# A change to a kernel

A Trainium2 kernel in raw Bass. Each change is traced through the code before it is run; then its result is given, and at the end why.

## The inputs

From the reference program:

~~~python
D_MODEL = 1024
BATCH = 1
SEQ = 1024
DEPTH = 1
DEC_BATCH = 8
DEC_SEQ = 1
PAST_LEN = 1024
PAGE_SIZE = 128
D_RNN = D_MODEL
LRU_BLOCKS = 4
LRU_BW = D_RNN // LRU_BLOCKS
CONV_W = 4
LRU_C = 8.0
NSA_HEADS = 8
NSA_KV = 2
NSA_GRP = NSA_HEADS // NSA_KV
NSA_HD = 64
CMP_STRIDE = 16
CMP_LEN = 2 * CMP_STRIDE
CMP_HID = 2 * NSA_HD
SEL_BLK = 64
TOP_N = 16
WINDOW = 512
Q_BLOCK = 128
MEM_HEADS = 4
MEM_HD = 128
N_MEM = 256
REL_BUCKETS = 32
REL_MAX_DIST = 128
D_FF = -(-8 * D_MODEL // (3 * 256)) * 256
N_BRANCH = 3
EPS = 1e-6
NEG = -1e30
FORCE_SCORE = 1e6
SPLITS = (D_RNN, D_RNN, NSA_HEADS * NSA_HD, 3 * 2 * NSA_KV * NSA_HD, 3 * NSA_HEADS, MEM_HEADS * MEM_HD, N_BRANCH * D_MODEL)
N_IN = sum(SPLITS)
kernel_name = 'griffin_nsa_memory_hybrid_step'
~~~

The reference program's inputs, by name, type and shape:

~~~text
x_prompt: float32 [1, 1024, 1024]
x_sample: float32 [8, 1, 1024]
mem_prompt: float32 [1, 256, 1024]
cache_cmp_kv: float32 [1, 80, 128, 2, 2, 64]
cache_sel_kv: float32 [1, 80, 128, 2, 2, 64]
page_table: int32 [8, 8]
cache_win_kv: float32 [1, 8, 512, 2, 2, 64]
cache_mem_kv: float32 [1, 8, 256, 2, 4, 128]
state_lru_h: float32 [1, 8, 1024]
state_conv: float32 [1, 8, 3, 1024]
rel_bias: float32 [32, 8]
norm_mix: float32 [1, 1024]
w_in: float32 [1, 1024, 6936]
conv_w: float32 [1, 4, 1024]
conv_b: float32 [1, 1024]
w_lru_a: float32 [1, 4, 256, 256]
b_lru_a: float32 [1, 1024]
w_lru_i: float32 [1, 4, 256, 256]
b_lru_i: float32 [1, 1024]
lru_lambda: float32 [1, 1024]
g_nsa_q: float32 [1, 64]
g_nsa_k: float32 [1, 3, 64]
pe_cmp_k: float32 [1, 32, 64]
w_cmp_k1: float32 [1, 2048, 128]
w_cmp_k2: float32 [1, 128, 64]
pe_cmp_v: float32 [1, 32, 64]
w_cmp_v1: float32 [1, 2048, 128]
w_cmp_v2: float32 [1, 128, 64]
norm_mem: float32 [1, 1024]
w_mem_kv: float32 [1, 1024, 1024]
g_mem_q: float32 [1, 128]
g_mem_k: float32 [1, 128]
w_up_a: float32 [1, 1024, 1024]
w_up_b: float32 [1, 512, 1024]
w_up_m: float32 [1, 512, 1024]
w_o: float32 [1, 1024, 1024]
norm_ffn: float32 [1, 1024]
w_ffn_gate: float32 [1, 1024, 2816]
w_ffn_up: float32 [1, 1024, 2816]
w_ffn_down: float32 [1, 2816, 1024]
~~~

## The kernel

This version passes the check below. Parts that the changes do not touch are left out, as marked.

~~~python
from contextlib import ExitStack
import math
import numpy as np
import concourse.bass as bass
from concourse import mybir
F32 = mybir.dt.float32
F32R = mybir.dt.float32r
I32 = mybir.dt.int32
ACT = mybir.ActivationFunctionType
ALU = mybir.AluOpType
AX = mybir.AxisListType.X
P = 128
D = 1024
KT = D // P
NP_ = 1024
NS = 8
# ... lines 17 to 20 left out
G, R, HD = 2, 4, 64
MH = 4
QT = NP_ // P
PAGES = 8
NCMP = 63
NCK = 64
WIN = 512
FFG = 11
EPS = 1e-6
NEGV = -1e30
RLEN, RMAX = 512, 360
CU = 120
# ... lines 33 to 38 stand in the diff
def sb_of(nc, ctx, tag):
    return lambda name, shape, dt=F32: ctx.enter_context(nc.sbuf_tensor(f"{tag}_{name}", shape, dt))
def ps_of(nc, ctx, tag):
    return lambda name, shape: ctx.enter_context(nc.psum_tensor(f"{tag}_{name}", shape, F32))
PHASE_SEMS = {"last": [], "now": []}
# ... lines 44 to 46 left out
    def sem(name):
        s = ctx.enter_context(nc.semaphore(f"{tag}_{name}"))
        PHASE_SEMS["now"].append(s)
        return s
# ... lines 51 to 59 left out
def front(nc, d, per, h_hi, h_lo, ahead):
    NRAW, NW, NZ = 3, 3, 4
# ... lines 62 to 81 left out
    with ExitStack() as ctx:
        sb, sem = sb_of(nc, ctx, "fr"), sem_of(nc, ctx, "fr")
# ... lines 84 to 86 left out
        raw = sb("raw", [P, NRAW, KT, P])
        w_hi = sb("w_hi", [P, NW, KT, P], F32R)
        w_lo = sb("w_lo", [P, NW, KT, P], F32R)
# ... lines 90 to 99 left out
        w_in = [sem(f"w_in{s}") for s in range(NRAW)]
# ... lines 101 to 143 left out
        def _(sp):
            clear_last(sp)
            def w_load(w):
                if w >= NRAW:
                    sp.wait_ge(wlo_done, w - NRAW + 1)
                k, u = W[w]
                sp.dma_start(raw[:, w % NRAW], (d["w_in"] if k == "t" else d["w_mem"])[u]).then_inc(w_in[w % NRAW], 16)
# ... lines 151 to 173 left out
            w_load(0)
            x_load(0)
            sp.dma_start(per["vec"][:], d["vec"]).then_inc(vec_in, 16)
            w_load(1)
            for k in range(1, KT):
                x_load(k)
                if k == 4:
                    sp.dma_start(per["ones"][:], d["ones"]).then_inc(one_in, 16)
                    w_load(2)
# ... lines 183 to 191 left out
            for n in range(NI + 2):
                if n + 3 < len(W):
                    w_load(n + 3)
                if n == 5:
                    sp.dma_start(ahead["rel"][:], d["rel"]).then_inc(ahead_in, 16)
                    sp.dma_start(ahead["hot"][:], d["hot"]).then_inc(ahead_in, 16)
                    sp.dma_start(ahead["pt"][:], d["page_table"]).then_inc(ahead_in, 16)
                    sp.dma_start(ahead["nm"][:], d["nm_kc"]).then_inc(ahead_in, 16)
                if n in (7, 9):
                    kv = (n - 7) // 2
                    sp.dma_start(ahead["w1"][:, kv], d["w_c1"][kv]).then_inc(ahead_in, 16)
# ... lines 203 to 216 left out
        def _(pool):
            def w_low(w):
                pool.wait_ge(whi_done, w + 1)
                pool.tensor_tensor(w_lo[:, w % NW], raw[:, w % NRAW], w_hi[:, w % NW].bitcast(F32),
                                   ALU.subtract).then_inc(wlo_done, 1)
            pool.memset(graw[:], 0.0).then_inc(clr_done, 1)
            w_low(0)
            w_low(1)
            w_low(2)
            pool.wait_ge(ghi_done, 1)
            pool.tensor_tensor(gw[:, :, 32:32 + GC], graw[:, :, 32:32 + GC], gw[:, :, 0:GC].bitcast(F32),
                               ALU.subtract).then_inc(glo_done, 1)
            for w in range(3, len(W)):
                w_low(w)
        @block.scalar
        def _(act):
            def w_high(w):
                act.wait_ge(w_in[w % NRAW], 16 * (w // NRAW + 1))
                if w >= NW:
                    act.wait_ge(mm_done, pos[w - NW] + 1)
                act.activation(w_hi[:, w % NW], raw[:, w % NRAW], ACT.Copy).then_inc(whi_done, 1)
            def x_high(k):
                act.wait_ge(x_in[k], 16)
                act.activation(h_hi[:, k, 0:T], x[:, k, 0:T], ACT.Identity, scale=per["vec"][:, V_MIX + k:V_MIX + k + 1])
# ... lines 241 to 262 left out
            def turned(n):
# ... lines 264 to 267 left out
                if kind(n) == "tok":
                    act.activation(o_of(n)[:, 0:NP_].rearrange("p (b n) -> p b n", b=2), bank[:, 6:8, :],
                                   ACT.Copy).then_inc(t_done, 1)
                else:
                    act.activation(o_of(n), bank[:, 6, 0:NMEM], ACT.Copy).then_inc(t_done, 1)
# ... lines 273 to 286 left out
            act.activation(gw[:], graw[:], ACT.Copy).then_inc(ghi_done, 1)
            for n in range(2):
                act.wait_ge(mm_done, n + 1)
                act.activation(z_of(n).rearrange("p (c n) -> p c n", c=NCH), acc[n][:, :, 0:CW], ACT.Copy).then_inc(raw_ev, 1)
# ... lines 291 to 306 left out
        def _(pe):
# ... lines 308 to 340 left out
            def products(n, k):
                s = n % 2
                if kind(n) == "gate":
                    for p, h in enumerate((h_hi, h_lo)):
# ... lines 345 to 350 left out
                hi, lo = (hm_hi, hm_lo) if mem else (h_hi, h_lo)
                for p, (a, h) in enumerate(((w_hi, hi), (w_hi, lo), (w_lo, hi))):
# ... lines 353 to 390 left out
        def _(dve):
# ... lines 392 to 426 left out
            for k in range(KT):
                dve.wait_ge(xhi_done, k + 1)
                dve.scalar_tensor_tensor(h_lo[:, k, 0:T], x[:, k, 0:T], per["vec"][:, V_MIX + k:V_MIX + k + 1],
                                         h_hi[:, k, 0:T].bitcast(F32), ALU.mult, ALU.subtract)
                dve.scalar_tensor_tensor(hm_lo[:, k], x[:, k, T:XC], per["vec"][:, V_MEM + k:V_MEM + k + 1],
                                         hm_hi[:, k].bitcast(F32), ALU.mult, ALU.subtract).then_inc(xlo_done, 1)
# ... lines 433 to 443 left out
            for n in range(2):
                dve.wait_ge(raw_ev, n + 1)
                dve.tensor_tensor(z_of(n), z_of(n), rstd[:, 0:T], ALU.mult).then_inc(ev_done, 1)
            for n in range(2, NI):
# ... lines 448 to 462 stand in the diff
        lo = sb("lo", [P, 2, SEQ, NCK])
        hd = sb("hd", [P, 2, SEQ, NCK])
        kc = sb("kc", [P, SEQ * NCK])
        sq = sb("sq", [P, SEQ * NCK])
        vc = zc[0:NCK].rearrange("p k n -> p (k n)")[:, 0:SEQ * P].rearrange("p (s n) -> p s n", n=P)
        ps_lo = [ps(f"lo{s}", [P, NS, NCK]) for s in range(2)]
        ps_hi = [ps(f"hi{s}", [P, NS, NCK]) for s in range(2)]
        ps_pr = [ps(f"pr{s}", [P, 8, NCK]) for s in range(2)]
        ps_o = ps("o", [P, NS * NCK])
        ps_p = ps("p", [P, 8, NCK])
# ... lines 473 to 478 stand in the diff
                                                                 sem("c_out"))
        sq_done, ms_mm, rt_done, rc_done, kc_done = sem("sq_done"), sem("ms_mm"), sem("rt_done"), sem("rc_done"), sem("kc_done")
        block = ctx.enter_context(nc.Block())
        COMBOS = [(kv, g) for kv in range(2) for g in range(2)]
        CUTS = (0, 20, 42, NS * PAGES)
        def table(h):
            flat = lo[:].rearrange("p s b c -> p (s b c)")
            return f[:, h] if h < 4 else flat[:, (h - 4) * RLEN:(h - 3) * RLEN] if h < 6 else (kc, sq)[h - 6][:, 0:RLEN]
        def table_bank(h):
            return (ps_lo[0], ps_lo[1], ps_hi[0], ps_hi[1])[h % 4][:].rearrange("p b c -> p (b c)")
        def pages(eng, part, first, last):
            with eng.Fori(first, last) as i:
                page = eng.value_load(pt[0:1, bass.ds(i, 1)], min_val=0, max_val=d["cmp_pool"].shape[0] - 1)
                eng.dma_start(pool_x[:, bass.ds(i, 1), :].rearrange("p a n -> p (a n)"),
                              d["cmp_pool"][bass.ds(page, 1)].rearrange("a p n -> p (a n)")).then_inc(pg_in[part], 16)
# ... lines 494 to 499 stand in the diff
            sp.dma_start(zc[:, 0, :], d["z"][U_CMPK][:, 0:NP_]).then_inc(zc_in, 16)
            sp.dma_start(zc[:, 1, :], d["z"][U_CMPV][:, 0:NP_]).then_inc(zc_in, 16)
            for kv in range(2):
                sp.dma_start(w2[:, kv], d["w_c2"][kv]).then_inc(w_in, 16)
            pages(sp, 0, 0, 8)
            sp.wait_ge(zr_done, 2)
            for g in range(2):
                for s in range(2):
                    sp.dma_start(cp[s * HD:(s + 1) * HD, :, g].rearrange("p k a c -> p k (a c)"),
                                 zr[g * HD:(g + 1) * HD, :, s]).then_inc(cp_in, 16)
            for h in range(8):
# ... lines 511 to 516 stand in the diff
            sp.dma_start(d["vc"], vc).then_inc(c_out, 16)
            sp.wait_ge(c_out, 32)
            sp.wait_ge(f_out, 16 * 8)
        @block.vector
        def _(dve):
# ... lines 522 to 527 left out
            for kv in range(2):
                dve.tensor_copy(zr[:, kv].rearrange("p s (a c) -> p s a c", a=8),
# ... lines 530 to 536 left out
            for n, (kv, g) in enumerate(COMBOS):
                s = n % 2
                dve.wait_ge(lo_ev, 2 * n + 2)
                dve.tensor_tensor(hd[:, s, 0:NS, 0:NCMP], lo[:, s, 0:NS, 0:NCMP], ps_hi[s][:, :, 1:NCK], ALU.add).then_inc(sum_done, 1)
                dve.tensor_tensor(hd[:, s, NS, 0:NCMP], lo[:, s, NS, 0:NCMP], ps_pr[s][:, 1, 1:NCK], ALU.add).then_inc(sum_done, 1)
                if kv == 0:
                    if g == 1:
                        dve.wait_ge(o_mm, 2)
                        dve.tensor_copy(kc[:, 0:NS * NCK], ps_o[:]).then_inc(o_ev, 1)
                        dve.tensor_copy(kc[:, NS * NCK:], ps_p[:, 0, :]).then_inc(o_ev, 1)
# ... lines 547 to 549 left out
                        dve.scalar_tensor_tensor(kc[:], kc[:], nm[:, P + 1:P + 2], sq[:], ALU.mult, ALU.mult).then_inc(kc_done, 1)
                else:
                    dve.wait_ge(o_mm, n + 1)
                    dve.tensor_copy(vc[:, 0:NS, g * HD:(g + 1) * HD], ps_o[0:NCK, :].rearrange("p (b n) -> p b n", b=NS)).then_inc(o_ev, 1)
                    dve.tensor_copy(vc[:, NS, g * HD:(g + 1) * HD], ps_p[0:NCK, 0, :]).then_inc(o_ev, 1)
                    if n == 3:
                        dve.wait_ge(o_ev, 6)
        @block.scalar
        def _(act):
            pages(act, 1, CUTS[1], CUTS[2])
            act.wait_ge(pos_done, 1)
# ... lines 561 to 566 stand in the diff
                act.activation(lo[:, s, 0:NS], ps_lo[s][:], ACT.Identity, bias=pos[:, kv:kv + 1]).then_inc(lo_ev, 1)
                act.activation(lo[:, s, NS], ps_pr[s][:, 0], ACT.Identity, bias=pos[:, kv:kv + 1]).then_inc(lo_ev, 1)
                act.wait_ge(sum_done, 2 * n + 2)
                act.activation(hd[:, s, :, 0:NCMP], hd[:, s, :, 0:NCMP], ACT.Gelu_apprx_tanh).then_inc(act_done, 1)
                if n == 1:
# ... lines 572 to 574 left out
                    act.activation(sq[:, 0:NS * NCK], ps_o[:], ACT.Sqrt, bias=nm[:, P:P + 1])
                    act.activation(sq[:, NS * NCK:], ps_p[:, 0, :], ACT.Sqrt, bias=nm[:, P:P + 1]).then_inc(rt_done, 1)
        @block.tensor
        def _(pe):
            def table_product(h):
                if h >= 4:
                    pe.wait_ge(bias_ev, h - 3)
                pe.matmul(table_bank(h), rel[:, h, :], hot[:], start=True, stop=True).then_inc(bias_mm, 1)
            for h in range(4):
                table_product(h)
            for kv, v0 in enumerate((V_PEK, V_PEV)):
                for i in range(16):
                    mm = pe.matmul(ps_p[:, 0, kv:kv + 1], w1[:, kv, i, :], per["vec"][:, v0 + i:v0 + i + 1],
# ... lines 588 to 591 left out
            pe.wait_ge(cp_in, 64)
            def samples(n):
# ... lines 594 to 597 left out
                for half, o in ((0, ps_lo[s]), (1, ps_hi[s])):
                    for a in range(8):
                        c0 = ((kv * 2 + g) * 8 + a) * 8
                        mm = pe.matmul(o[:].rearrange("p b c -> p (b c)").rearrange("p (i c) -> p i c", c=8),
                                       w1[:, kv, half * 8 + a, :], pool_x[:, :, c0:c0 + 8], start=(a == 0), stop=(a == 7))
                mm.then_inc(mm_done, 1)
            def prompt(n):
# ... lines 605 to 608 left out
                for half in range(2):
                    for a in range(8):
                        pe.matmul(ps_pr[s][:, half, :], w1[:, kv, half * 8 + a, :], cp[:, kv, g, a, :],
                                  start=(a == 0), stop=(a == 7))
            def output(n):
# ... lines 614 to 621 left out
                else:
# ... lines 623 to 626 left out
                    for b in range(NS):
                        pe.matmul(ps_o[0:NCK, b * HD:(b + 1) * HD], hd[:, s, b], w2[:, 1, :], start=True, stop=True)
                    mm = pe.matmul(ps_p[0:NCK, 0, :], hd[:, s, NS], w2[:, 1, :], start=True, stop=True)
# ... lines 630 to 633 left out
            pe.wait_ge(w_in, 32)
# ... lines 635 to 642 left out
            pe.wait_ge(sq_done, 1)
            pe.wait_ge(o_ev, 2)
            pe.matmul(ps_o[:], nm[:, 0:P], sq[:, 0:NS * NCK], start=True, stop=True)
            pe.matmul(ps_p[:, 0, :], nm[:, 0:P], sq[:, NS * NCK:], start=True, stop=True).then_inc(ms_mm, 1)
            prompt(3)
# ... lines 648 to 653 stand in the diff
    HALF = [(g, br) for g in range(G) for br in ("sel", "win", "cmp")]
# ... lines 655 to 660 stand in the diff
    def at(J):
        b, j = J // NJ, J % NJ
        return b, b // 2, j // NH, HALF[j % NH]
    def tiles(J):
        _, qt, _, (_, br) = at(J)
# ... lines 666 to 668 left out
    def width(J):
        return NCMP if branch(J) == "cmp" else tiles(J)[1] * P
# ... lines 671 to 691 left out
    for n in range(NBLK):
# ... lines 693 to 701 left out
        assert unit_at[4 * n + 3] + 4 <= SIG[n] + 10
    q_at = {NJ * b + 8: (b + 1, 0) for b in range(NB - 1)}
    q_at.update({NJ * b + 2: (b, 1) for b in range(NB)})
    END = SIG[-1] + 19
    LAST = max(NST + 2, END)
    with ExitStack() as ctx:
        sb, ps, sem = sb_of(nc, ctx, "att"), ps_of(nc, ctx, "att"), sem_of(nc, ctx, "att")
# ... lines 709 to 733 stand in the diff
        q_raw = per["rstd"][:, T:XC].rearrange("p (g n) -> p g n", g=G)
        xc = sb("xc", [P, 2, T])
        ri = sb("ri", [P, 4, T])
        r, ig = ri[:, 0:2], ri[:, 2:4]
# ... lines 738 to 744 left out
        k_raw = [pr[:], xc[:, :, 0:NP_], ptr[:, 0, 0:G * NCK].rearrange("p (g n) -> p g n", g=G)]
# ... lines 746 to 750 left out
        f_in, f_out = [sem("f_in0"), sem("f_in1")], [sem(f"f_out{s}") for s in range(4)]
        f_hi, f_lo, f_mm, f_ev = (sem(x) for x in ("f_hi", "f_lo", "f_mm", "f_ev"))
# ... lines 753 to 774 left out
        def gate_use(n, e):
            t, which, half = e // 4, e // 2 % 2, e % 2
            return t, (wa, wi)[which], half * 512, 2 * which + t
        @block.sync
# ... lines 779 to 786 stand in the diff
                sp.wait_ge(f_ev, g + 1)
                sp.dma_start(d["z"][UNITS[u]][:, c * CW:(c + 1) * CW], zf[:, g % 4]).then_inc(f_out[g % 4], 16)
            def unit_stored(u):
                for g in range(3 * u, 3 * u + 3):
                    sp.wait_ge(f_out[g % 4], 16 * (g // 4 + 1))
            def q_load(b, s):
                if b + s:
                    sp.wait_ge(q_lo, 2 * b + s)
                src = d["zn"][2 + 2 * (b % 2) + s][:, (b // 2) * P:(b // 2 + 1) * P].rearrange("(g p) n -> p g n", g=G)
# ... lines 796 to 802 left out
            def recurrence(n, k, m):
                if k == 0:
# ... lines 805 to 809 left out
                    sp.dma_start(xp[:, :, CWD - 1:], d["z"][U_LX + 2 * n:U_LX + 2 * n + 2].rearrange("a p n -> p a n")).then_inc(xp_in, 16)
# ... lines 811 to 821 left out
                        unit_stored(u)
                    sp.wait_ge(b_done, 2 * n + 2)
                    sp.dma_start(e_[:], d["z"][U_LG + 2 * n:U_LG + 2 * n + 2].rearrange("a p n -> p a n")).then_inc(lg_in, 16)
                if m == 17:
# ... lines 826 to 833 stand in the diff
                src = keys[x]
                for half in range(2):
                    sp.dma_start(k_raw[x][half * HD:(half + 1) * HD], src.rearrange("(g p) n -> p g n", g=G)).then_inc(k_in, 16)
            sp.dma_start(near[:].rearrange("p g r n -> p (g r) n"),
                         bass.AP(d["dist"].tensor, RMAX - P, [[8 * RLEN - 1, P], [RLEN, 8], [1, 2 * P]])).then_inc(c_in, 16)
            sp.dma_start(strip, bass.AP(d["dist"].tensor, 16 * 40 - 505, [[8 * RLEN - 1, P], [RLEN, 8], [1, 384]])).then_inc(c_in, 16)
            w_load(2)
# ... lines 841 to 844 left out
            sp.dma_start(cmask[:], d["cmask"][:, 56:56 + NCMP]).then_inc(c_in, 16)
            w_load(3)
# ... lines 847 to 851 left out
            for J in range(LAST):
                b, j = J // NJ, J % NJ
                for u in range(NU):
                    if u >= 4 and unit_at[u - 4] + 2 == J or u == 4 and unit_at[0] + 2 < 0 and J == 0:
                        w_load(u)
# ... lines 857 to 880 left out
            sp.wait_ge(y_out, 32 * NBLK)
        @block.gpsimd
        def _(pool):
            pool.memset(cstrip[:, :, :, 0:24], 0.0).then_inc(m_done, 1)
# ... lines 885 to 897 stand in the diff
                    w_low(u)
            for J in range(NST):
                for u in range(2, NU):
                    if unit_at[u - 2] == J:
                        w_low(u)
# ... lines 903 to 908 left out
        def _(pe):
            def scores(J):
                b, qt, s, (g, br) = at(J)
                k0, n = tiles(J)[0], width(J)
                keys = {"sel": k_sel, "win": k_win, "cmp": k_cmp}[br]
# ... lines 914 to 922 left out
                for c in range(0, n, 512):
                    w = min(512, n - c) + (br == "cmp")
                    for p in range(2):
                        mm = pe.matmul(S[J % 2][:, c:c + w], q[:, s, p, g, :], keys[:, g, k0 * P + c:k0 * P + c + w],
# ... lines 927 to 953 left out
            def values(J):
# ... lines 955 to 959 left out
                for x in range(groups(J)):
                    vg = vgroup(J, x)
                    pe.wait_ge(s_te, tgroup[J, x] + 1)
                    for t in range(4 * x, min(4 * x + 4, nk)):
                        if br == "cmp":
                            lhs, rhs = ptr[0:NCMP, vg % 4, 0:P], v_cmp[0:NCMP, g * HD:(g + 1) * HD]
# ... lines 966 to 970 left out
            def turn(b, s):
                tg = turn_no[b, s]
                pe.wait_ge(s_te, tg - 1)
                pe.wait_ge(s_acc, NJ * b + NH * s + NH)
# ... lines 975 to 982 stand in the diff
                    k = x // 3
                    w, h = ((w_hi, h_hi), (w_hi, h_lo), (w_lo, h_hi))[x % 3]
                    mm = pe.matmul(facc[:, 0:CW], w[:, u % 2, k, :], h[:, k, c * CW:(c + 1) * CW], start=(x == 0), stop=(x == 23))
                if x0 == 18:
                    mm.then_inc(f_mm, 1)
            for tick in ticks[-1]:
                filler(tick)
            pe.wait_ge(c_in, 16 * 7)
            scores(0)
            for J in range(NST):
# ... lines 993 to 996 left out
                for tick in ticks[J]:
                    filler(tick)
# ... lines 999 to 1005 left out
            values(NST - 1)
            turn(NB - 1, 1)
            for tick in ticks[NST]:
                filler(tick)
# ... lines 1010 to 1018 stand in the diff
                act.wait_ge(s_max, J + 1)
                act.activation(pr[:, J % 2, 0:n], S[J % 2][:, 0:n], ACT.Exp, bias=nmx[:, J % 2:J % 2 + 1],
                               accum_out=rs[:, J % 2:J % 2 + 1]).then_inc(s_exp, 1)
            def copies(J):
                nk = tiles(J)[1]
                for x in range(groups(J)):
                    vg, tg = vgroup(J, x), tgroup[J, x]
                    m = min(4, nk - 4 * x) * P
                    w = NCMP if branch(J) == "cmp" else P
# ... lines 1028 to 1030 left out
                    act.activation(ptr[0:w, vg % 4, 0:m], tp[tg % 2][0:w, 0:m], ACT.Copy).then_inc(s_te, 1)
            def turned(b, s):
# ... lines 1033 to 1036 left out
                act.activation(oT[:, s], tp[tg % 2][:, 0:P], ACT.Copy).then_inc(s_te, 1)
            def gate_read(J):
# ... lines 1039 to 1043 left out
                if e < 8:
                    _, _, c, x = gate_use(n, e)
                    act.activation(ri[:, x, c:c + 512], o, ACT.Copy).then_inc(ge_done, 1)
                else:
                    act.activation(ri[:, :, NP_:T], o[:, 0:4 * NS].rearrange("p (x n) -> p x n", n=NS), ACT.Copy).then_inc(ge_done, 1)
# ... lines 1049 to 1090 left out
                    act.wait_ge(gw_done, 2 * n + t + 1)
                    act.activation(xc[:, t], xc[:, t], ACT.Tanh, scale=GC * GA).then_inc(gt_done, 1)
            def q_high(b, s):
                act.wait_ge(q_in, 32 * (2 * b + s + 1))
                if b:
# ... lines 1096 to 1103 stand in the diff
                act.activation(keys[:], k_raw[x], ACT.Copy).then_inc(k_hi, 1)
            for u in range(2, NU):
                if unit_at[u - 2] == -1:
                    w_high(u)
            probs(0)
# ... lines 1109 to 1132 left out
        def _(dve):
# ... lines 1134 to 1163 left out
            def evict(g):
# ... lines 1165 to 1167 left out
                dve.wait_ge(f_mm, g + 1)
                dve.tensor_tensor(zf[:, g % 4], facc[:, 0:CW], per["rstd"][:, c * CW:(c + 1) * CW],
                                  ALU.mult).then_inc(f_ev, 1)
            def maxima(J):
                b, qt, s, (g, br) = at(J)
                x, n, rr = S[J % 2], width(J), 2 * (b % 2) + s
                if J % NH == 0:
                    gt = per["gate"][:, qt, :].rearrange("p (g r c) -> p g r c", g=G, r=R)
# ... lines 1176 to 1186 left out
                dve.tensor_reduce(nmx[:, J % 2:J % 2 + 1], x[:, 0:n], AX, ALU.max, negate=True).then_inc(s_max, 1)
            def masked(J):
                _, qt, _, (_, br) = at(J)
                if br == "cmp" and qt == 0:
                    pm = pr[:, J % 2, 0:NCMP]
                    dve.wait_ge(s_exp, J + 1)
                    dve.tensor_tensor(pm, pm, cmask[:], ALU.mult).then_inc(s_pm, 1)
            def coefficient(J):
# ... lines 1195 to 1198 left out
                if br == "cmp" and qt == 0:
                    dve.wait_ge(s_pm, J // 3 + 1)
                    chain(dve.tensor_reduce(v, pr[:, J % 2, 0:NCMP], AX, ALU.add))
# ... lines 1202 to 1268 left out
            for x, keys in enumerate((k_sel, k_win, k_cmp)):
                dve.wait_ge(k_hi, x + 1)
                dve.tensor_tensor(keys[HD:], k_raw[x][HD:], keys[HD:].bitcast(F32), ALU.subtract).then_inc(k_lo, 1)
# ... lines 1272 to 1299 left out
def memory_and_samples(nc, d, per, up):
    x_hi, x_lo, raw, w_hi, w_lo, z = up
# ... lines 1302 to 1313 left out
    assert done == 12 * (KT - 1)
# ... lines 1315 to 1324 left out
    with ExitStack() as ctx:
        sb, sem = sb_of(nc, ctx, "sam"), sem_of(nc, ctx, "sam")
# ... lines 1327 to 1337 left out
        pt = sb("pt", [1, NS * PAGES], I32)
        qs = sb("qs", [P, R, NS])
        qb = sb("qb", [P, NS, RW])
        kn = sb("kn", [P, NS, 2 + NCK])
        vnew = sb("vnew", [1, NS, 2, P])
        vc = sb("vc", [NCK, NS, P])
# ... lines 1344 to 1350 left out
        lc = sb("lc", [RW, NCK])
        sc = sb("sc", [RW, 16])
        sel = sb("sel", [RW, 4, NB])
        keep = sb("keep", [RW, NCK])
# ... lines 1355 to 1371 left out
        xu_hi, xu_lo, f_hi, f_lo, f_mm, f_ev = (sem(x) for x in ("xu_hi", "xu_lo", "f_hi", "f_lo", "f_mm", "f_ev"))
# ... lines 1373 to 1385 left out
        def place(kind, b):
            i = ITEMS.index((kind, b - b % 2 if kind in ("kw", "vw") else b))
            landed = 16 * sum(PAGES if ITEMS[x][0] in ("ks", "vs") else 2 if ITEMS[x][0] in ("kw", "vw") else 1
# ... lines 1389 to 1393 left out
        def ring_load(eng, i):
# ... lines 1395 to 1400 left out
            if kind in ("ks", "vs"):
# ... lines 1402 to 1404 left out
                with eng.Fori(0, PAGES) as x:
                    page = eng.value_load(pt[0:1, bass.ds(x + b * PAGES, 1)], min_val=0, max_val=src.shape[0] - 1)
# ... lines 1407 to 1421 left out
        def _(sp):
            clear_last(sp)
            def constants(b):
                if b == 0:
# ... lines 1426 to 1428 left out
                    sp.dma_start(kn[:, :, 2:], d["kcT"][:, 0:NS * NCK].rearrange("p (b c) -> p b c", b=NS)).then_inc(c_in, 16)
# ... lines 1430 to 1434 left out
                sp.dma_start(b_far[b * 8:(b + 1) * 8, :],
                             bass.AP(dist, RMAX - P, [[RLEN, 8], [1, P + 1]])).then_inc(b_in, 16)
                sp.dma_start(b_cmp[b * 8:(b + 1) * 8, :],
                             bass.AP(dist, 16 * 40 - 633, [[RLEN, 8], [16, 23]]), allow_slow_non_contiguous=True).then_inc(b_in, 16)
# ... lines 1439 to 1444 left out
            sp.dma_start(pt[:], d["page_table"]).then_inc(pt_in, 16)
# ... lines 1446 to 1465 left out
        def _(pool):
            pool.wait_ge(m_in, 32)
            ring_load(pool, 1)
            for k in range(KT):
                pool.wait_ge(xu_hi, k + 1)
                pool.tensor_tensor(x_lo[:, k], z[:, k], x_hi[:, k].bitcast(F32), ALU.subtract).then_inc(xu_lo, 1)
# ... lines 1472 to 1474 left out
        def _(pe):
            def filler(p):
                for tick in ticks[p]:
                    u, c, g, x0 = tick // 12, tick // 4 % 3, tick // 4, 6 * (tick % 4)
                    if tick % 12 == 0:
                        pe.wait_ge(f_lo, u + 1)
# ... lines 1481 to 1489 left out
                    if x0 == 18:
                        mm.then_inc(f_mm, 1)
# ... lines 1492 to 1517 left out
            def sample_scores(b):
# ... lines 1519 to 1524 left out
                pe.matmul(S3[0:RW, 0:2 + NCK], lhs, kn[:, b, :], start=st, stop=sp_).then_inc(k_mm, 1)
            def memory_scores(b):
                keys = landed("km", b)
# ... lines 1528 to 1580 left out
            pe.matmul(S5[0:RW, 0:NCMP], grp[:], lc[:, 0:NCMP], start=True, stop=True).then_inc(tp_done, 1)
# ... lines 1582 to 1617 left out
        def _(act):
# ... lines 1619 to 1625 left out
            def turned(j):
# ... lines 1627 to 1629 left out
                act.activation(ptr[:, j % 2], tp[j % 2][:, 0:NMEM], ACT.Copy).then_inc(s_te, 1)
            def output(j):
# ... lines 1632 to 1635 left out
                act.activation(oT[:, m % 2, h], O[j % 2][:, 0:P], ACT.Copy).then_inc(s_oe, 1)
            def w_load(u):
                if u >= 2:
                    act.wait_ge(f_lo, u - 1)
                src = d["w_up"][2 * u] if u < KT else d["w_up"][2 * (u - KT) + 1]
                act.dma_start(raw[:, u % 2], src).then_inc(u_in[u % 2], 16)
            def w_high(u):
                act.wait_ge(u_in[u % 2], 16 * (u // 2 + 1))
                if u >= 2:
                    act.wait_ge(f_mm, 3 * (u - 1))
                act.activation(w_hi[:, u % 2], raw[:, u % 2], ACT.Copy).then_inc(f_hi, 1)
            def x_high(k):
                act.wait_ge(x_in[k], 16)
                act.activation(x_hi[:, k], z[:, k], ACT.Copy).then_inc(xu_hi, 1)
# ... lines 1650 to 1686 left out
            act.activation(lc[:, 0:NCMP], lc[:, 0:NCMP], ACT.Exp, bias=sc[:, 0:1], accum_out=sc[:, 1:2]).then_inc(e_done, 1)
# ... lines 1688 to 1703 left out
        def _(dve):
# ... lines 1705 to 1709 left out
            def w_low(u):
                dve.wait_ge(f_hi, u + 1)
                dve.tensor_tensor(w_lo[:, u % 2], raw[:, u % 2], w_hi[:, u % 2].bitcast(F32), ALU.subtract).then_inc(f_lo, 1)
            def evict(p):
                for g in chunks[p]:
# ... lines 1715 to 1717 left out
                    dve.wait_ge(f_mm, g + 1)
# ... lines 1719 to 1771 left out
            dve.tensor_reduce(sc[:, 0:1], lc[:, 0:NCMP], AX, ALU.max, negate=True).then_inc(a_done, 1)
# ... lines 1773 to 1780 left out
            dve.tensor_scalar(lc[:, 0:NCMP], lc[:, 0:NCMP], sc[:, 6:7], None, ALU.mult).then_inc(g_mm, 1)
# ... lines 1782 to 1820 left out
            dve.tensor_copy(pT[0:NCMP, 12], S7[0:NCMP, 4 * RW:5 * RW]).then_inc(te_done, 1)
# ... lines 1822 to 1847 left out
def tail(nc, d, per, up):
# ... lines 1849 to 1855 left out
    xa_hi, xa_lo, raw, w_hi, w_lo, z, w_sum = up
    with ExitStack() as ctx:
        sb, sem = sb_of(nc, ctx, "tl"), sem_of(nc, ctx, "tl")
# ... lines 1859 to 1975 left out
        def _(sp):
            clear_last(sp)
            def w_load(u):
                src = d["w_up"][2 * u + 1] if u < U_O else d["w_o"][u - U_O] if u < U_F else d["w_ff"][u - U_F]
                if 3 <= u < U_F + 2:
                    sp.wait_ge(wlo_done, u - 1)
                elif u >= U_F + 2:
                    v = u - U_F
                    if v < 8:
                        sp.wait_ge(flo, 2 * v - 2)
                    else:
                        i, x = v // 6, v % 6
                        n = 2 * (i - 1)
                        if x < 2:
                            sp.wait_ge(flo, NC0 + NC * (i - 1) - 2 + 2 * x)
                        else:
                            n += x // 2 - 1
                            if x % 2 == 0:
                                sp.wait_ge(flo, first_of(n) + 2)
                                sp.wait_ge(s_done, sums_no(n, 5))
                            else:
                                sp.wait_ge(flo, first_of(n) + NPR)
                sp.dma_start(raw[:, u % 2], src).then_inc(wr_in[u % 2], 16)
# ... lines 1999 to 2039 left out
        def _(act):
            def w_part(u):
# ... lines 2042 to 2046 left out
                act.activation(w_hi[:, u % 2], raw[:, u % 2], ACT.Copy).then_inc(whi_done, 1)
            def x_part(k):
                slot, landed, n = place(k)
                act.wait_ge(landed, n)
                act.activation(x_hi[:, k], slot, ACT.Copy).then_inc(xhi_done, 1)
# ... lines 2052 to 2055 left out
            def m_part(k):
                act.wait_ge(add_done, 2 * k + 2)
                act.activation(m_hi[:, k], z[:, k], ACT.Copy).then_inc(mhi_done, 1)
# ... lines 2059 to 2087 left out
            def vt_high(q):
                act.wait_ge(t_done, q + 1)
                act.activation(t_cols(xa_hi, q, None), tt, ACT.Copy).then_inc(vt_hi, 1)
            def vl_high(half):
                act.wait_ge(t_done, 4)
                act.wait_ge(d_mm, 8 * (half + 1))
                act.activation(t_cols(xa_hi, 3, half), tt[:, 2 * half * HT:2 * (half + 1) * HT], ACT.Copy).then_inc(vl_hi, 1)
# ... lines 2095 to 2100 left out
            def w_high(c):
                if c >= NC0 + NC * (FFG - 1):
                    return
                what, i, n, r = kind(c)
                if what == "pair" and r in (4, 5):
                    act.wait_ge(s_done, sums_no(n, r))
                else:
                    slot_free(act, c)
                    if what == "pair" and r in (2, 3):
                        sums_ready(act, n)
                    else:
                        raw_in(act, c, False)
                act.activation(fw_hi[:, c % 4], w_source(c), ACT.Copy).then_inc(fhi, 1)
# ... lines 2114 to 2118 left out
            def a_high_one(j):
                act.wait_ge(gu_ev, 2 * j + 2)
                act.activation(a_one[j][0], g, ACT.Copy).then_inc(ahi_done, 1)
            def copy_p1(n):
# ... lines 2123 to 2125 left out
                act.activation(halves(gate_up(n)[0]), acc_of(n, 0), ACT.Copy).then_inc(pev_a, 1)
            def copy_u2(n):
# ... lines 2128 to 2130 left out
                act.activation(halves(gate_up(n)[1]), acc_of(n, 2), ACT.Copy).then_inc(pev_a, 1)
            def copy_p5(n):
# ... lines 2133 to 2135 left out
                act.activation(halves(gate_up(n)[3]), acc_of(n, 3), ACT.Copy).then_inc(pev_a, 1)
# ... lines 2137 to 2146 left out
            def a_high(n):
# ... lines 2148 to 2152 left out
                act.activation(a_hi[j], tmp[:, 3 + j], ACT.Copy).then_inc(ahi_done, 1)
# ... lines 2154 to 2223 left out
        def _(pool):
            pchains = [0]
            def w_part(u):
                pool.wait_ge(whi_done, u + 1)
                pool.tensor_tensor(w_lo[:, u % 2], raw[:, u % 2], w_hi[:, u % 2].bitcast(F32), ALU.subtract).then_inc(wlo_done, 1)
            def m_part(k):
                pool.wait_ge(mhi_done, k + 1)
                pool.tensor_tensor(m_lo[:, k], z[:, k], m_hi[:, k].bitcast(F32), ALU.subtract).then_inc(mlo_pool, 1)
# ... lines 2232 to 2238 left out
            def vl_low(half):
                pool.wait_ge(vl_hi, half + 1)
                pool.tensor_tensor(t_cols(xa_lo, 3, half), tt[:, 2 * half * HT:2 * (half + 1) * HT], t_cols(xa_hi, 3, half).bitcast(F32),
                                   ALU.subtract).then_inc(vl_lo, 1)
            def w_low(c):
                if c >= NC0 + NC * (FFG - 1):
                    return
                pool.wait_ge(fhi, c + 1)
                pool.tensor_tensor(fw_lo[:, c % 4], w_source(c), fw_hi[:, c % 4].bitcast(F32), ALU.subtract).then_inc(flo, 1)
            def sums_two(n):
# ... lines 2249 to 2256 left out
                pool.tensor_tensor(s2, s1, block_of(0, 0), ALU.subtract).then_inc(ps_done, 1)
# ... lines 2258 to 2262 left out
            def a_low_one(j):
                pool.wait_ge(ahi_done, j + 1)
                pool.tensor_tensor(a_one[j][1], g, a_one[j][0].bitcast(F32), ALU.subtract).then_inc(alo_done, 1)
# ... lines 2266 to 2277 left out
            def a_low(n):
                j = n % 2
                pool.wait_ge(ahi_done, 2 + n + 1)
                pool.tensor_tensor(a_lo[j], tmp[:, 3 + j], a_hi[j].bitcast(F32), ALU.subtract).then_inc(alo_done, 1)
# ... lines 2282 to 2328 left out
            w_low(NC0 + 1)
            w_low(NC0 + 2)
            w_low(NC0 + 3)
            vl_low(1)
            for i in range(1, FFG):
                pair(2 * i - 2)
                pair(2 * i - 1)
                for c in range(4):
                    w_low(NC0 + NC * i + c)
# ... lines 2338 to 2340 left out
        def _(pe):
            def triple(a, s, k, hi, lo, x0, first, last):
                for n, (wt, x) in enumerate(((w_hi, hi), (w_hi, lo), (w_lo, hi))):
                    for c in range(NCH):
                        mm = pe.matmul(a[:, c, 0:CW], wt[:, s, k, :], x[:, x0, c * CW:(c + 1) * CW],
                                       start=first and n == 0, stop=last and n == 2)
                return mm
            G = 0
# ... lines 2349 to 2351 left out
            for u in range(U_O):
                for k0 in (0, 4):
                    pe.wait_ge(wlo_done, u + 1)
                    if G == 1:
                        pe.wait_ge(r_ev, 1)
                    elif G >= 2:
                        pe.wait_ge(ev_done, G - 1)
                    for k in range(k0, k0 + 4):
                        if u == 0:
                            pe.wait_ge(xlo_done, k + 1)
                        mm = triple(acc[G % 2], u % 2, k, x_hi, x_lo, k, k == k0, k == k0 + 3)
                    mm.then_inc(mm_done, 1)
                    G += 1
            for m in range(KT):
                pe.wait_ge(wlo_done, U_O + m + 1)
                pe.wait_ge(ev_done, G - 1)
                for k in range(KT):
                    if m == 0:
                        split_ready(pe, k)
                    mm = triple(acc[G % 2], m % 2, k, m_hi, m_lo, k, k == 0, k == KT - 1)
                mm.then_inc(mm_done, 1)
                G += 1
# ... lines 2374 to 2475 left out
        def _(dve):
# ... lines 2477 to 2481 left out
            def x_part(k):
                dve.wait_ge(xhi_done, k + 1)
                dve.tensor_tensor(x_lo[:, k], place(k)[0], x_hi[:, k].bitcast(F32), ALU.subtract).then_inc(xlo_done, 1)
            def m_part(k):
                dve.wait_ge(mhi_done, k + 1)
                dve.tensor_tensor(m_lo[:, k], z[:, k], m_hi[:, k].bitcast(F32), ALU.subtract).then_inc(mlo_dve, 1)
# ... lines 2488 to 2517 left out
            def x_low(m):
                dve.wait_ge(fx_hi, m + 1)
                dve.scalar_tensor_tensor(x_tile(x_lo, m), halves(h[:, m]), per["vec"][:, V_FFN + m:V_FFN + m + 1],
                                         x_tile(x_hi, m).bitcast(F32), ALU.mult, ALU.subtract).then_inc(fx_lo, 1)
            def differences(q):
# ... lines 2523 to 2525 left out
                dve.scalar_tensor_tensor(t1, h[:, 2 * q, 0:HT], nvec[:, 2 * q:2 * q + 1], b12, ALU.mult, ALU.subtract).then_inc(ch, 1)
# ... lines 2527 to 2530 left out
                chain(dve.scalar_tensor_tensor(t2, h[:, 2 * q + 1, HT:], v, t1, ALU.mult, ALU.subtract))
                dve.scalar_tensor_tensor(b12, h[:, 2 * q + 1, 0:HT], v, t2, ALU.mult, ALU.subtract).then_inc(t_done, 1)
            def vt_low(q):
                dve.wait_ge(vt_hi, q + 1)
                dve.tensor_tensor(t_cols(xa_lo, q, None), tt, t_cols(xa_hi, q, None).bitcast(F32), ALU.subtract).then_inc(vt_lo, 1)
# ... lines 2536 to 2544 left out
            def sums_two(n):
# ... lines 2546 to 2548 left out
                dve.tensor_tensor(s2, s1, block_of(0, 0), ALU.subtract).then_inc(ds_done, 1)
            def sum_s3(n):
# ... lines 2551 to 2553 left out
                dve.tensor_tensor(fw_sum[:, c % 4], block_of(0, 0), block_of(1, 0), ALU.subtract).then_inc(s_done, 1)
            def sum_s4(n):
# ... lines 2556 to 2558 left out
                dve.tensor_tensor(fw_sum[:, c % 4], block_of(0, 1), s2, ALU.subtract).then_inc(s_done, 1)
# ... lines 2560 to 2618 left out
def program(nc, d):
# ... lines 2620 to 2631 left out
    d["dist"] = scratch("dist", [P, 8, RLEN])
    d["kcT"] = scratch("kcT", [P, (NS + 1) * NCK])
    d["vc"] = scratch("vc", [NCK, NS + 1, P])
    with ExitStack() as ctx:
        sb = sb_of(nc, ctx, "per")
        per = {"ident": sb("ident", [P, P]), "ones": sb("ones", [P, P]), "vec": sb("vec", [P, NV]), "eps": sb("eps", [P, 1]),
               "gate": sb("gate", [P, QT, 24]),
               "soft": [ctx.enter_context(nc.semaphore(f"soft{n}")) for n in range(31)]}
        with ExitStack() as part:
# ... lines 2641 to 2652 stand in the diff
            x_hi, x_lo, raw = sbu("x_hi", [P, KT, T], F32R), sbu("x_lo", [P, KT, T], F32R), sbu("raw", [P, 2, KT, P])
            w_hi = sbu("w_hi", [P, 2, KT, P], F32R)
            with ExitStack() as view:
                w_sum = sb_of(nc, view, "up")("w_sum", [P, 2, KT, P])
            w_lo = sbu("w_lo", [P, 2, KT, P], F32R)
            up = x_hi, x_lo, raw, w_hi, w_lo, sbu("z", [P, KT, T])
# ... lines 2659 to 2664 left out
def _constants():
    f = np.float32
    hot = np.zeros((33, RLEN), f)
    for i in range(RLEN):
        dist = RMAX - i
        if dist < 0:
            hot[32, i] = NEGV
        else:
            hot[_bucket(dist), i] += 1
            hot[31, i] -= 1
# ... lines 2675 to 2679 left out
    return {
        "ident": np.eye(P, dtype=f), "ones": one, "hot": hot,
# ... lines 2682 to 2685 left out
        "cmask": (qi >= 16 * (ui - 56) + 31).astype(f),
# ... lines 2687 to 2689 left out
def _layout(x):
# ... lines 2691 to 2694 left out
    def units(w, cols=None):
# ... lines 2696 to 2699 left out
    w_in = x["w_in"][0]
# ... lines 2701 to 2708 left out
    ua, ub, um = units(x["w_up_a"][0]), units(x["w_up_b"][0][order]), units(x["w_up_m"][0])
    ubm = np.concatenate([ub, um], 2)
    w_up = np.concatenate([np.stack([ua, ubm], 1).reshape(16, P, KT, P), zero])
    gu = np.stack([units(x["w_ffn_gate"][0]), units(x["w_ffn_up"][0])], 1).reshape(FFG, 4, P, KT, P)
# ... lines 2713 to 2723 left out
    out = {
# ... lines 2725 to 2727 left out
        "w_in": np.concatenate([units(w_in, np.concatenate(cols)), zero]), "w_mem": units(x["w_mem_kv"][0]),
        "w_ng": w_in[:, 3328:3352].reshape(KT, P, 24).transpose(1, 0, 2),
# ... lines 2730 to 2732 left out
        "rel": np.concatenate([np.repeat(x["rel_bias"][:, :, None], P, 2), np.ones((1, 8, P), np.float32)]),
# ... lines 2734 to 2746 left out
        "page_table": x["page_table"].reshape(1, NS * PAGES),
        "w_up": w_up, "w_o": units(x["w_o"][0]), "w_ff": w_ff,
# ... lines 2749 to 2753 left out
def kernel(**inputs):
# ... lines 2755 to 2767 left out
    kv = got["kvT"].reshape(3, 2, P, T).transpose(0, 3, 1, 2).reshape(3, T, 2, G, HD)
# ... lines 2769 to 2772 left out
    res = (y[None, :NP_], y[NP_:, None], kv[0][None, None, :NP_], kv[0][None, NP_:, None],
           kv[1][None, None, :NP_], kv[1][None, NP_:, None], kv[2][None, None, NP_ - WIN:NP_],
           got["win_out"].reshape(1, NS, WIN, 2, G, HD), mem[None, None], h[None, 0:1], h[None, 1:], cv[None, None], cvs[None])
    return tuple(np.ascontiguousarray(a) for a in res)
~~~

## The check

Each version is built for the chip and then run in the instruction-level simulator with its race detector on. The run must end, and the outputs must be finite and agree with the reference within bounds. A version can fail by a data race, a semaphore race, a deadlock, NaN or inf, wrong values, a read of memory that it has not written, or a refusal by the build. The simulator fills memory that was never written with NaN and refuses most reads of bytes that still belong to an earlier tile.

## Change 1, to the kernel above

~~~diff
--- before.py
+++ after.py
@@ -33,6 +33,7 @@
 U_CMPK, U_CMPV, U_SELV, U_WINV, U_SELK, U_WINK, U_Q, U_MQ, U_LX, U_LG, U_MG = 0, 1, 2, 3, 4, 5, 6, 10, 14, 22, 30
 NU_IN = 54
 NHN = 10
+FIRST_UNITS = (U_LX, U_LX + 1)
 FRONT_UNITS = (0, 1, 2, 3, 4, 5, 6, 7, 8, 9, 10, 11, 12, 13)
 V_MIX, V_MEM, V_FFN, V_GMK, V_PEK, V_PEV, NV = 0, 8, 16, 24, 25, 41, 57
 L_CW, L_CB, L_BA, L_BI, L_LAM, NL = 0, 4, 5, 6, 7, 8
@@ -448,15 +449,16 @@
                 evict(n)
                 if n > 2 and kind(n - 1) in ("norm", "mnorm"):
                     head_norm(n - 1)
-def compress(nc, d, per, ahead):
+def compress(nc, d, per, ahead, first):
     rel, hot, w1, nm, pt = (ahead[x] for x in ("rel", "hot", "w1", "nm", "pt"))
     SEQ = NS + 1
     with ExitStack() as ctx:
         sb, ps, sem = sb_of(nc, ctx, "cmp"), ps_of(nc, ctx, "cmp"), sem_of(nc, ctx, "cmp")
+        zr = sb("zr", [P, 2, 2, 8 * NCK])
         f = sb("f", [P, 4, RLEN])
+        sb("first_end", [P, 512])
         pool_x = sb("pool_x", [P, NS * PAGES, 256])
         zc = sb("zc", [P, 2, NP_])
-        zr = sb("zr", [P, 2, 2, 8 * NCK])
         cp = sb("cp", [P, 2, 2, 8, NCK])
         w2 = sb("w2", [P, 2, HD])
         pos = sb("pos", [P, 2])
@@ -473,6 +475,7 @@
         pg_in, zc_in, zr_done, cp_in, pos_mm, pos_done = ([sem("pg_in0"), sem("pg_in1"), per["soft"][0]], sem("zc_in"), sem("zr_done"),
                                                           sem("cp_in"), sem("pos_mm"), sem("pos_done"))
         w_in = sem("w_in")
+        next_in, next_hi, next_lo = sem("next_in"), sem("next_hi"), sem("next_lo")
         bias_mm, bias_ev, f_out = sem("bias_mm"), sem("bias_ev"), sem("f_out")
         mm_done, lo_ev, sum_done, act_done, o_mm, o_ev, z_done, c_out = (sem("mm_done"), sem("lo_ev"), sem("sum_done"),
                                                                  sem("act_done"), sem("o_mm"), sem("o_ev"), sem("z_done"),
@@ -494,6 +497,10 @@
         @block.gpsimd
         def _(pool):
             pages(pool, 2, CUTS[2], CUTS[3])
+            for u in range(2):
+                pool.wait_ge(next_hi, u + 1)
+                pool.tensor_tensor(first["lo"][:, u], first["raw"][:, u], first["hi"][:, u].bitcast(F32),
+                                   ALU.subtract).then_inc(next_lo, 1)
         @block.sync
         def _(sp):
             clear_last(sp)
@@ -511,6 +518,9 @@
                 sp.wait_ge(bias_ev, h + 1)
                 sp.dma_start(d["dist"][:, h, :], table(h)).then_inc(f_out, 16)
             pages(sp, 0, 8, CUTS[1])
+            sp.wait_ge(cp_in, 64)
+            for u in range(2):
+                sp.dma_start(first["raw"][:, u], d["w_in"][FIRST_UNITS[u]]).then_inc(next_in, 16)
             sp.wait_ge(kc_done, 1)
             sp.dma_start(d["kcT"], kc[:]).then_inc(c_out, 16)
             sp.wait_ge(o_ev, 6)
@@ -561,6 +571,9 @@
             act.wait_ge(f_out, 16 * 8)
             for n, (kv, g) in enumerate(COMBOS):
                 s = n % 2
+                if n < 2:
+                    act.wait_ge(next_in, 32)
+                    act.activation(first["hi"][:, n], first["raw"][:, n], ACT.Copy).then_inc(next_hi, 1)
                 act.wait_ge(mm_done, n + 1)
                 if n >= 2:
                     act.wait_ge(sum_done, 2 * (n - 1))
@@ -648,6 +661,7 @@
             samples(3)
             output(2)
             output(3)
+            pe.wait_ge(next_lo, 2)
 def attention_and_recurrence(nc, d, per, h_hi, h_lo):
     NJ, NH, NB, CWD, NBLK = 12, 6, 2 * QT, 4, 4
     NST = NB * NJ
@@ -655,6 +669,7 @@
     UNITS = [U_LX + 2 * (n // 4) + n % 4 if n % 4 < 2 else U_LG + 2 * (n // 4) + n % 4 - 2 for n in range(4 * NBLK)]
     UNITS += list(range(U_MG, NU_IN))
     NU = len(UNITS)
+    assert tuple(UNITS[:2]) == FIRST_UNITS
     PRE = 24
     GC, GA = math.sqrt(2 / math.pi), 0.044715
     TICKS = ((4,),) * 3 + ((2, 2, 2, 1, 1) * 4 + (2,) * 4,) * (QT - 3)
@@ -709,25 +724,25 @@
         k_sel = sb("k_sel", [P, G, NP_], F32R)
         k_win = sb("k_win", [P, G, NP_], F32R)
         k_cmp = sb("k_cmp", [P, G, NCK], F32R)
+        cmask = sb("cmask", [P, NCMP])
+        nmx = sb("nmx", [P, 2])
+        raw = sb("raw", [P, 2, KT, P])
+        w_hi = sb("w_hi", [P, 2, KT, P], F32R)
+        w_lo = sb("w_lo", [P, 2, KT, P], F32R)
         v_sel = sb("v_sel", [P, QT, P])
         v_win = sb("v_win", [P, QT, P])
         v_cmp = sb("v_cmp", [NCK, P])
         near = sb("near", [P, G, R, 2 * P])
         wmask = sb("wmask", [P, P])
         cstrip = sb("cstrip", [P, G, R, CU - 40])
-        cmask = sb("cmask", [P, NCMP])
         q = sb("q", [P, 2, 2, G, P], F32R)
         pr = sb("pr", [P, 2, NP_])
         ptr = sb("ptr", [P, 4, 4 * P])
         gsl = sb("gsl", [P, 2, G, 3])
-        nmx = sb("nmx", [P, 2])
         rs = sb("rs", [P, 2])
         cf = sb("cf", [P, 2, 2])
         oacc = sb("oacc", [P, 2, P])
         oT = sb("oT", [P, 2, P])
-        raw = sb("raw", [P, 2, KT, P])
-        w_hi = sb("w_hi", [P, 2, KT, P], F32R)
-        w_lo = sb("w_lo", [P, 2, KT, P], F32R)
         zf = sb("zf", [P, 4, CW])
         xp = sb("xp", [P, 2, CWD - 1 + T])
         a = xp[:, :, CWD - 1:]
@@ -779,8 +794,8 @@
         def _(sp):
             clear_last(sp)
             def w_load(u):
-                if u >= 2:
-                    sp.wait_ge(f_lo, u - 1)
+                if u >= 4:
+                    sp.wait_ge(f_lo, u - 3)
                 sp.dma_start(raw[:, u % 2], d["w_in"][UNITS[u]]).then_inc(f_in[u % 2], 16)
             def z_store(g):
                 u, c = g // 3, g % 3
@@ -826,8 +841,6 @@
                     sp.wait_ge(y_done, 2 * n + 2)
                     sp.dma_start(rows("o_lru", n), ig).then_inc(y_out, 16)
                     sp.dma_start(rows("hT", n), r[:, :, NP_ - 1:T]).then_inc(y_out, 16)
-            w_load(0)
-            w_load(1)
             q_load(0, 0)
             keys = (d["zn"][0][:, 0:NP_], d["zn"][1][:, 0:NP_], d["kcT"][:, NS * NCK:])
             for x in (2, 0, 1):
@@ -885,13 +898,11 @@
             pool.memset(cstrip[:, :, :, 24:], NEGV).then_inc(m_done, 1)
             pool.memset(xp[:, :, 0:CWD - 1], 0.0).then_inc(m_done, 1)
             def w_low(u):
-                pool.wait_ge(f_hi, u + 1)
+                pool.wait_ge(f_hi, u - 1)
                 pool.tensor_tensor(w_lo[:, u % 2], raw[:, u % 2], w_hi[:, u % 2].bitcast(F32), ALU.subtract).then_inc(f_lo, 1)
             def q_low(b, s):
                 pool.wait_ge(q_hi, 2 * b + s + 1)
                 pool.tensor_tensor(q[:, s, 1], q_raw, q[:, s, 0].bitcast(F32), ALU.subtract).then_inc(q_lo, 1)
-            w_low(0)
-            w_low(1)
             q_low(0, 0)
             for u in range(2, NU):
                 if unit_at[u - 2] == -1:
@@ -975,8 +986,8 @@
                 pe.transpose(tp[tg % 2][:, 0:P], oacc[:, s], per["ident"][:]).then_inc(s_tp, 1)
             def filler(tick):
                 u, c, g, x0 = tick // 12, tick // 4 % 3, tick // 4, 6 * (tick % 4)
-                if tick % 12 == 0:
-                    pe.wait_ge(f_lo, u + 1)
+                if tick % 12 == 0 and u >= 2:
+                    pe.wait_ge(f_lo, u - 1)
                 if x0 == 0 and g:
                     pe.wait_ge(f_ev, g)
                 for x in range(x0, x0 + 6):
@@ -1010,9 +1021,8 @@
         @block.scalar
         def _(act):
             def w_high(u):
-                act.wait_ge(f_in[u % 2], 16 * (u // 2 + 1))
-                if u >= 2:
-                    act.wait_ge(f_mm, 3 * (u - 1))
+                act.wait_ge(f_in[u % 2], 16 * (u // 2))
+                act.wait_ge(f_mm, 3 * (u - 1))
                 act.activation(w_hi[:, u % 2], raw[:, u % 2], ACT.Copy).then_inc(f_hi, 1)
             def probs(J):
                 n = width(J)
@@ -1096,8 +1106,6 @@
                     act.wait_ge(s_mm, NJ * (b - 1) + NH * s + NH)
                 act.activation(q[:, s, 0], q_raw, ACT.Copy).then_inc(q_hi, 1)
             act.wait_ge(m_done, 3)
-            w_high(0)
-            w_high(1)
             q_high(0, 0)
             act.wait_ge(k_in, 16 * 6)
             for x, keys in enumerate((k_sel, k_win, k_cmp)):
@@ -2641,12 +2649,17 @@
             sbh = sb_of(nc, part, "h")
             h_hi, h_lo = sbh("hi", [P, KT, T], F32R), sbh("lo", [P, KT, T], F32R)
             per["rstd"] = sbh("rstd", [P, XC])
+            with ExitStack() as view:
+                sbv = sb_of(nc, view, "next")
+                sbv("keys", [P, 2 * G * NP_ + G * NCK + 72])
+                first = {"raw": sbv("raw", [P, 2, KT, P]), "hi": sbv("w_hi", [P, 2, KT, P], F32R),
+                         "lo": sbv("w_lo", [P, 2, KT, P], F32R)}
             with ExitStack() as early:
                 sbe = sb_of(nc, early, "ahead")
-                ahead = {"rel": sbe("rel", [33, 8, P]), "hot": sbe("hot", [33, RLEN]), "w1": sbe("w1", [P, 2, 16, P]),
-                         "nm": sbe("nm", [P, P + 2]), "pt": sbe("pt", [1, NS * PAGES], I32)}
+                ahead = {"w1": sbe("w1", [P, 2, 16, P]), "nm": sbe("nm", [P, P + 2]), "pt": sbe("pt", [1, NS * PAGES], I32),
+                         "rel": sbe("rel", [33, 8, P]), "hot": sbe("hot", [33, RLEN])}
                 front(nc, d, per, h_hi, h_lo, ahead)
-                compress(nc, d, per, ahead)
+                compress(nc, d, per, ahead, first)
             attention_and_recurrence(nc, d, per, h_hi, h_lo)
         with ExitStack() as part:
             sbu = sb_of(nc, part, "up")
~~~

### Trace

1. Hunks in order.
- Constant: `FIRST_UNITS` = (14, 15).
- `compress`: takes `first`. `zr` moves ahead of `f`, and a 2 KiB spacer `first_end` is added before `pool_x`.
- New semaphores: `next_in`, `next_hi`, `next_lo`.
- Pool: after its pages, two subtractions into `first["lo"]`.
- SP: `wait_ge(cp_in, 64)`, then two loads into `first["raw"]`.
- Act: two copies into `first["hi"]`. PE: a final `wait_ge(next_lo, 2)`.
- Attention: an assert on `UNITS`. `cmask`, `nmx`, `raw`, `w_hi` and `w_lo` move up behind `k_cmp`.
- Attention counts: units 0 and 1 leave `w_load`, `w_high` and `w_low`; the `f_lo`, `f_hi`, `f_in` indices shift.
- `program`: a view that reserves `keys` and then allocates the three `first` buffers, is released, and is followed by `ahead` in a new order.

2. Do `first` and attention's `raw`, `w_hi`, `w_lo` share addresses? Let B be the end of `rstd`.
- View: `keys` has 4096+128+72 = 4296 floats, 17184 B. So raw is B+17184..25376, hi is ..33568, lo is ..41760.
- Attention opens its allocations with `k_sel` 8192, `k_win` 8192, `k_cmp` 512, `cmask` 252 and `nmx` 8.
- Unpadded these make 17156, which would not match. With each padded to 32 B they make 8192+8192+512+256+32 = 17184, a match.
- The 72 floats are exactly 256+32 B, so the constant fits a 32 B rounding. The allocator's rounding is not printed; the agreement of this sum and the next one is what supports it.

3. `ahead` with the same rounding: `w1` 16384, `nm` 520→544, `pt` 256, again 17184. `rel` is then 17184..21280 and `hot` ..23328. In `compress`, `zr` is 23328..31520, `f` ..39712, `first_end` ..41760, and `pool_x` starts at 41760, exactly where lo ends.
- raw lies on `rel`, `hot` and the first 2 KiB of `zr`.
- hi lies on the rest of `zr` and on `f[:, 0]`.
- lo lies on `f[:, 1:4]` and the spacer.
- `w1`, `nm`, `pt` and `pool_x` are untouched, and they are the ones still needed by later matmuls and page loads.

4. Is the raw load ordered after the reads of `rel` and `hot`? These are read by `pe.matmul(table_bank(h), rel[:, h, :], hot[:], ...).then_inc(bias_mm, 1)`. SP has passed `sp.wait_ge(bias_ev, h + 1)` for h = 0..7 before the loads. The evicting lines that raise `bias_ev` are left out; they read the bank that the product fills, so eight of them imply eight finished products. For `zr`, the readers are the four `cp` DMAs, 4×16 = 64, and SP waits for the full 64. The Trainium skill's DMA page says that only the full increment means all engines have landed; 64 is the total of all four, so no partial count can meet it.

5. The writes into hi and lo. Act runs `act.wait_ge(f_out, 16 * 8)` just before the COMBOS loop, so all eight table stores have finished, the four that read `f` (h < 4) included. At n=0 `wait_ge(next_in, 32)` covers both loads and, through SP, the `cp_in` wait, so `zr` is dead too. At n=1 the same wait already holds. Pool subtracts u after `next_hi` u+1, which act raises after the `f_out` wait, so `f[:, 1:4]` is free by a chain.

6. Could act's new wait at n=0 block the loads? SP reaches them through `bias_ev` 8, its own pages 8..20 and `cp_in` 64. `cp_in` needs `zr_done`, raised by the vector engine at the start of its stream. None of these needs `lo_ev` or anything act does inside the loop. PE's closing wait needs pool, which needs act n=1, which needs `mm_done` 1 and `sum_done` from n=0. The chain has no cycle.

7. Space in `compress`, in bytes. Per: 512+512+256+32+768 = 2080. `h_hi` and `h_lo`: 2×8×1032×4 = 66048. `rstd`: 1288×4 = 5152 (XC = T+256 from the `q_raw` view). So B = 73280. Adding 41760 gives 115040; `pool_x` 65536 → 180576; `zc` → 188768; `cp` → 196960; `w2` → 197472; `pos` → 197504; `lo` and `hd` 4608 each → 206720; `kc` and `sq` 2304 each → 211328. The SBUF page gives about 208 KiB usable, about 212,800, so about 1,500 B remain.

8. The phase crossing. PE in attention reads `w_hi` and `w_lo` slots 0 and 1 with no `f_lo` wait, since `filler` waits only for u >= 2. PE itself passed `wait_ge(next_lo, 2)`, and pool passed `next_hi` 2, so both products are visible to PE. SP's `w_load(2)` now overwrites raw slot 0 without a wait; its earlier readers are act and pool in the previous block. Is SP ordered behind them? Act opens `compress` with `pages(act, ...)` into bytes of front's released buffers with no wait, so the block boundary must order engines; with PE holding `next_lo` 2 at that boundary, both readers have completed.

9. Counts in attention.
- u=2: `f_in[0]` 16, `f_mm` 3 (unit 0's three chunks), `f_hi` becomes 1, `w_low(2)` waits 1, `f_lo` becomes 1, filler waits 1.
- u=3: `f_in[1]` 16, `f_mm` 6, `f_hi` 2, `f_lo` 2.
- u=4: `w_load` waits `f_lo` 1, which is `w_low(2)`, the last reader of slot 0; `f_in[0]` 32.
- Last u: `w_high` waits `f_mm` 3(u-1), all chunks of unit u-2.
Each is the old value less two units, and f_mm is unshifted because PE still counts units 0 and 1. Other waits on these semaphores in left-out lines cannot be checked.

10. Are the bytes read under a name that never wrote them? `att_w_hi` and `att_w_lo` slots 0 and 1 are first read holding what `next_w_hi` and `next_w_lo` wrote at the same addresses and dtype. The existing `w_sum`, released before `w_lo` is allocated over it, shows that handles from a released scope are usable and that overlaps are accepted, though not this read across names. The bytes are written, so no NaN arises. `UNITS[:2]` equals (14, 15) by the assert, so the values are the right weights.

11. Operand legality: the pool subtraction has SBUF operands only, the same form as attention's `w_low`. The activation is a Copy to F32R as in `w_high`.

12. No fault was followed to a failure. The riskiest access is PE's unguarded first read of `w_hi` and `w_lo` in attention; `pe.wait_ge(next_lo, 2)` together with the equal 17184 B prefixes closes it. What remains open is the 32 B rounding and the narrow margin of about 1,500 B. The forecast is that the version passes.

Verdict before the run: it passes the check (chance of passing: 77 in 100).

### Result

The version read memory that it had not written, or went out of bounds.

~~~text
RuntimeError: Attempt to read data for sbuf tensor att_w_hi (id: 54) accessed memory that's potentially conflicting with
  - next_w_hi (line 41, 
~~~

## Trying a fix

The message, cut after "line 41, ", refuses a read of `att_w_hi` because its bytes conflict with `next_w_hi`; line 41 is the allocation in `sb_of`. In `compress`, `act` writes both slots through `first["hi"]`. In attention, `filler` for units 0 and 1 reads the new handle from `w_hi = sb("w_hi", ...)`, and `w_high` now starts at unit 2, so nothing wrote `att_w_hi` before that read. Step 10 judged written bytes enough; the simulator also heeds the owning tensor. `w_lo` has the same slip. A repair must read through the handles that wrote while keeping their space reserved. Passing `first` in and binding the two names there covers every later use. `raw` needs no change: `w_load` writes `att_raw` before each read.

~~~diff
--- before.py
+++ after.py
@@ -663,5 +663,5 @@
             output(3)
             pe.wait_ge(next_lo, 2)
-def attention_and_recurrence(nc, d, per, h_hi, h_lo):
+def attention_and_recurrence(nc, d, per, h_hi, h_lo, first):
     NJ, NH, NB, CWD, NBLK = 12, 6, 2 * QT, 4, 4
     NST = NB * NJ
@@ -728,6 +728,7 @@
         nmx = sb("nmx", [P, 2])
         raw = sb("raw", [P, 2, KT, P])
-        w_hi = sb("w_hi", [P, 2, KT, P], F32R)
-        w_lo = sb("w_lo", [P, 2, KT, P], F32R)
+        sb("w_hi", [P, 2, KT, P], F32R)
+        sb("w_lo", [P, 2, KT, P], F32R)
+        w_hi, w_lo = first["hi"], first["lo"]
         v_sel = sb("v_sel", [P, QT, P])
         v_win = sb("v_win", [P, QT, P])
@@ -2661,5 +2662,5 @@
                 front(nc, d, per, h_hi, h_lo, ahead)
                 compress(nc, d, per, ahead, first)
-            attention_and_recurrence(nc, d, per, h_hi, h_lo)
+            attention_and_recurrence(nc, d, per, h_hi, h_lo, first)
         with ExitStack() as part:
             sbu = sb_of(nc, part, "up")
~~~

The first reads in `filler` now use the handles that `act` and `pool` wrote in `compress`, and later units write and read the same handles. The unbound allocations keep both buffers reserved, and the 17184 B prefix is unchanged, so no space total or semaphore count moves. The risk is a second fault behind the first: the unguarded `w_load(2)` at the phase crossing, or a left-out line that relies on the old counts. Both look sound in the printed code, so a pass is likely. Chance of passing: 84 in 100.

The patched version passed the check.

The run confirms that reading units 0 and 1 through `first["hi"]` and `first["lo"]` passes, with `raw` left on its own handle; the patched version was not run on a chip. The `w_lo` binding was not tested alone. By the trace's 32-byte rounding the addresses are unchanged, and no wait or transfer changes, so the patch only quiets the check. It gives up no overlap and no part of the change.

## Why change 1 failed

The deciding rule is the stated check: the simulator refuses most reads of bytes that still belong to an earlier tile, even when they have been written through that earlier tile.

Before the change, `w_load`, `w_high` and `w_low` filled attention's own buffers for units 0 and 1, and `pe.wait_ge(f_lo, u + 1)` held the products behind them. With 32-byte rounding both prefixes are equal, so a chip would read the right weights (not run).

The trace in hindsight. Step 10 met the place and dismissed it with "The bytes are written, so no NaN arises". The `w_sum` precedent did not reach the case, as the step itself says: it shows a released handle kept in use, not a new handle read before it is written.

Striking `w_load(0)`, `w_high(0)` and `w_low(0)` from the diff and asking who writes `att_w_hi` slot 0 under that name would have given the answer: nobody before `w_high(2)`, which itself waits for unit 0's products.

Step 12 then let `pe.wait_ge(next_lo, 2)` and equal prefixes close the access. Those settle order and address, not ownership. The patched version keeps both and changes the handles; it passes, which agrees with the prefix sums of steps 2 and 3 and the counts of step 9.

To carry over. When a change fills a buffer early through one handle and reads the same bytes later through a newly allocated handle, check that the reading handle itself is written before its first read; equal addresses and a correct wait do not satisfy this simulator.
